# A change to a kernel

A Trainium2 kernel in Tile. Each change is traced through the code before it is run; then its result is given, and at the end why.

## The reference

~~~python
import math
import jax, jax.numpy as jnp
from jax import lax
import numpy as np
D_MODEL = 1024
BATCH = 1
SEQ = 1024
DEPTH = 1
PLE_DIM = 256
MIX_WIDTH = D_MODEL
POOL_WIDTH = MIX_WIDTH // 2
POOL_WINDOWS = (2, 4, 8, 16)
N_POOL_GROUPS = len(POOL_WINDOWS)
POOL_GROUP = POOL_WIDTH // N_POOL_GROUPS
HEAD_DIM = 64
ATTN_WIDTH = MIX_WIDTH - POOL_WIDTH
N_Q_HEADS = ATTN_WIDTH // HEAD_DIM
N_KV_HEADS = 2
GQA_GROUP = N_Q_HEADS // N_KV_HEADS
KV_WIDTH = N_KV_HEADS * HEAD_DIM
IN_WIDTH = POOL_WIDTH + ATTN_WIDTH + 2 * KV_WIDTH
WINDOW = 128
BLOCK = 128
D_FF = 4 * D_MODEL
LN_EPS = 1e-5
DEEPNORM_ALPHA = (2 * DEPTH) ** 0.25
DEEPNORM_BETA = (8 * DEPTH) ** -0.25
NEG_INF = -1e30
kernel_name = "hymba_pool_swa_deepnorm_layer"
def layer_norm(x, g, b):
    xf = x.astype(jnp.float32)
    mu = jnp.mean(xf, axis=-1, keepdims=True)
    xc = xf - mu
    var = jnp.mean(xc * xc, axis=-1, keepdims=True)
    y = xc * lax.rsqrt(var + LN_EPS) * g.astype(jnp.float32) + b.astype(jnp.float32)
    return y.astype(x.dtype)
def alibi_slopes(n_heads):
    h = jnp.arange(1, n_heads + 1, dtype=jnp.float32)
    return jnp.exp2(-8.0 * h / n_heads)
def pool_mixer(u, w_pool, pool_scale):
    B, S, _ = u.shape
    uf = u.astype(jnp.float32)
    cs = jnp.pad(jnp.cumsum(uf, axis=1), ((0, 0), (1, 0), (0, 0)))
    t = jnp.arange(S)
    outs = []
    for g, w in enumerate(POOL_WINDOWS):
        sl = slice(g * POOL_GROUP, (g + 1) * POOL_GROUP)
        c = cs[..., sl]
        lo = jnp.maximum(t + 1 - w, 0)
        win_sum = c[:, 1:] - c[:, lo]
        count = (t + 1 - lo).astype(jnp.float32)[None, :, None]
        outs.append(win_sum / count - uf[..., sl])
    d = jnp.stack(outs, axis=2).astype(u.dtype)
    y = jnp.einsum('bsgc,gcd->bsgd', d, w_pool).reshape(B, S, POOL_WIDTH)
    return y * pool_scale
def sliding_window_attention(q, k, v, sinks):
    B, S = q.shape[:2]
    nb = S // BLOCK
    qb = q.reshape(B, nb, BLOCK, N_KV_HEADS, GQA_GROUP, HEAD_DIM)
    def band(a):
        ab = a.reshape(B, nb, BLOCK, N_KV_HEADS, HEAD_DIM)
        prev = jnp.pad(ab, ((0, 0), (1, 0), (0, 0), (0, 0), (0, 0)))[:, :-1]
        return jnp.concatenate([prev, ab], axis=2)
    kb, vb = band(k), band(v)
    scale = 1.0 / math.sqrt(HEAD_DIM)
    scores = jnp.einsum('bnqkgd,bnjkd->bnkgqj', qb, kb).astype(jnp.float32) * scale
    qi = jnp.arange(BLOCK)
    kj = jnp.arange(2 * BLOCK)
    dist = (qi[:, None] + BLOCK - kj[None, :])
    in_band = (dist >= 0) & (dist < WINDOW)
    key_pos = jnp.arange(nb)[:, None] * BLOCK - BLOCK + kj[None, :]
    mask = in_band[None] & (key_pos >= 0)[:, None, :]
    slopes = alibi_slopes(N_Q_HEADS).reshape(N_KV_HEADS, GQA_GROUP)
    bias = -slopes[:, :, None, None] * dist.astype(jnp.float32)[None, None]
    scores = jnp.where(mask[None, :, None, None], scores + bias[None, None], NEG_INF)
    sink = sinks.astype(jnp.float32).reshape(1, 1, N_KV_HEADS, GQA_GROUP, 1, 1)
    m = jnp.maximum(jnp.max(scores, axis=-1, keepdims=True), sink)
    e = jnp.exp(scores - m)
    denom = jnp.sum(e, axis=-1, keepdims=True) + jnp.exp(sink - m)
    probs = (e / denom).astype(v.dtype)
    out = jnp.einsum('bnkgqj,bnjkd->bnqkgd', probs, vb)
    return out.reshape(B, S, ATTN_WIDTH)
def setup_inputs(seed: int = 0) -> dict:
    key = jax.random.key(seed)
    ks = jax.random.split(key, 16)
    f32 = jnp.float32
    def nrm(k, shape, std):
        return jax.random.normal(k, shape, f32) * std
    return {
        "x": nrm(ks[0], (BATCH, SEQ, D_MODEL), 1.0),
        "p": nrm(ks[1], (DEPTH, BATCH, SEQ, PLE_DIM), 1.0),
        "w_in": nrm(ks[2], (DEPTH, D_MODEL, IN_WIDTH), D_MODEL ** -0.5),
        "w_pool": nrm(ks[3], (DEPTH, N_POOL_GROUPS, POOL_GROUP, POOL_GROUP), POOL_GROUP ** -0.5),
        "pool_scale": 1.0 + nrm(ks[4], (DEPTH, POOL_WIDTH), 0.1),
        "attn_sinks": nrm(ks[5], (DEPTH, N_Q_HEADS), 0.5),
        "w_out": nrm(ks[6], (DEPTH, MIX_WIDTH, D_MODEL), MIX_WIDTH ** -0.5 * DEEPNORM_BETA),
        "ln1_g": 1.0 + nrm(ks[7], (DEPTH, D_MODEL), 0.05),
        "ln1_b": nrm(ks[8], (DEPTH, D_MODEL), 0.02),
        "w_ff1": nrm(ks[9], (DEPTH, D_MODEL, D_FF), D_MODEL ** -0.5),
        "w_ff2": nrm(ks[10], (DEPTH, D_FF, D_MODEL), D_FF ** -0.5 * DEEPNORM_BETA),
        "ln2_g": 1.0 + nrm(ks[11], (DEPTH, D_MODEL), 0.05),
        "ln2_b": nrm(ks[12], (DEPTH, D_MODEL), 0.02),
        "w_ple": nrm(ks[13], (DEPTH, PLE_DIM, D_MODEL), PLE_DIM ** -0.5),
        "w_ple_gate": nrm(ks[14], (DEPTH, D_MODEL, D_MODEL), D_MODEL ** -0.5),
        "b_ple_gate": nrm(ks[15], (DEPTH, D_MODEL), 0.02),
    }
def reference(x, p, w_in, w_pool, pool_scale, attn_sinks, w_out, ln1_g, ln1_b,
              w_ff1, w_ff2, ln2_g, ln2_b, w_ple, w_ple_gate, b_ple_gate):
    B, S, _ = x.shape
    h = x
    for i in range(DEPTH):
        z = h @ w_in[i]
        u_pool = z[..., :POOL_WIDTH]
        q = z[..., POOL_WIDTH:POOL_WIDTH + ATTN_WIDTH].reshape(B, S, N_Q_HEADS, HEAD_DIM)
        k = z[..., POOL_WIDTH + ATTN_WIDTH:POOL_WIDTH + ATTN_WIDTH + KV_WIDTH].reshape(B, S, N_KV_HEADS, HEAD_DIM)
        v = z[..., POOL_WIDTH + ATTN_WIDTH + KV_WIDTH:].reshape(B, S, N_KV_HEADS, HEAD_DIM)
        y_pool = pool_mixer(u_pool, w_pool[i], pool_scale[i])
        y_attn = sliding_window_attention(q, k, v, attn_sinks[i])
        mix = jnp.concatenate([y_pool, y_attn], axis=-1) @ w_out[i]
        h = layer_norm(DEEPNORM_ALPHA * h + mix, ln1_g[i], ln1_b[i])
        ff = jnp.square(jax.nn.relu(h @ w_ff1[i])) @ w_ff2[i]
        h = layer_norm(DEEPNORM_ALPHA * h + ff, ln2_g[i], ln2_b[i])
        gate = jax.nn.sigmoid(h @ w_ple_gate[i] + b_ple_gate[i])
        h = h + gate * (p[i] @ w_ple[i])
    return h
_drawn_inputs = setup_inputs
def setup_inputs(seed=0):
    import zlib
    import numpy as np
    out = dict(_drawn_inputs(seed))
    spreads = {}
    factors = {'attn_sinks': 8.0, 'ln1_b': 3.163, 'ln2_b': 3.22, 'b_ple_gate': 8.0}
    for name, (base, spread) in spreads.items():
        noise = np.random.default_rng([zlib.crc32(name.encode()), seed]).standard_normal(out[name].shape)
        drawn = base * np.exp(spread * noise) if base else spread * noise
        out[name] = __import__('jax').numpy.asarray(drawn.astype(out[name].dtype))
    for name, factor in factors.items():
        out[name] = (out[name] * factor).astype(out[name].dtype)
    return out
~~~

## The kernel

This version passes the check below.

~~~python
import concourse.bass as bass
import concourse.tile as tile
from concourse import mybir
from concourse.masks import make_identity
from concourse._compat import with_exitstack
from contextlib import ExitStack
F32 = mybir.dt.float32
F32R = mybir.dt.float32r
AF = mybir.ActivationFunctionType
ALU = mybir.AluOpType
P = 128
D = 1024
S = 1024
HALF = 512
NT = S // P
NK = D // P
DFF = 4096
NPAIR = DFF // P // 2
NQUAD = NPAIR // 2
NH = 8
HD = 64
LN_EPS = 1e-5
ALPHA = 2.0 ** 0.25
WINDOWS = (2, 4, 8, 16)
PAD = 16
SLOPES = [2.0 ** -(h + 1) for h in range(NH)]
FIRST = ((3, 0, 1), (0, 0, 2), (1, 0, 2), (2, 0, 2), (3, 1, 2), (0, 2, 4), (1, 2, 4), (3, 2, 4), (2, 2, 4), (0, 4, 8), (3, 4, 6), (1, 4, 8), (2, 4, 8), (3, 6, 8))
PRODUCTS = {
    1: (((0, 0, 1), (1, 1, 1)), ((0, 0, 1), (1, 1, 1)), ((0, 0, 1), (1, 1, 1))),
    2: (((1, 0, 1), (1, 1, 1)), ((0, 0, 1),), ((1, 0, 1), (1, 1, -1))),
    3: (((0, 0, 1),), ((0, 1, 1), (1, 1, -1)), ((0, 1, 1),)),
    4: (((1, 1, 1),), ((1, 0, 1), (0, 0, -1)), ((1, 0, 1),)),
    5: (((0, 0, 1), (0, 1, 1)), ((1, 1, 1),), ((0, 0, -1), (0, 1, 1))),
    6: (((1, 0, 1), (0, 0, -1)), ((0, 0, 1), (0, 1, 1)), ((1, 1, 1),)),
    7: (((0, 1, 1), (1, 1, -1)), ((1, 0, 1), (1, 1, 1)), ((0, 0, 1),)),
}
SEQUENCE = (1, 5, 4, 3, 7, 6, 2)
MERGE = {7: 4, 6: 3}
QORDER = (6, 7, 0, 1, 2, 3, 4, 5)
NKEEP = 2
STEPS = {
    "a11": ("11", "A", False),
    "s2": ("T2", "B", False),
    "s3": ("T3", "Y", False),
    "s1": ("T1", "Z", False),
    "a12": ("21", "A", True),
    "s4": ("22", "Z", True),
    "a22": ("T4", "Y", True),
}
BLOCK = {"a11": 0, "a12": 1, "a21": 2, "a22": 3}
NPRE = 8
PLAIN = 4
HALVES = (slice(0, HALF), slice(HALF, D))
NLAST = NPAIR - 4
AHEAD = 4
@with_exitstack
def layer(ctx, tc, xT, x, pT, w_in, w_pool, pscale, sinks, w_out, ln1, w1, w2, ln2, w_ple, w_gate, bgate, bias, rcount, out):
    nc = tc.nc
    PSUM = bass.MemoryType.PSUM
    cp = ctx.enter_context(tc.tile_pool(name="cp", bufs=1))
    sb = ctx.enter_context(tc.tile_pool(name="sb", bufs=1))
    uid = [0]
    def nm(s):
        uid[0] += 1
        return f"{s}_{uid[0]}"
    def big(shape, dt=F32R):
        return sb.tile(shape, dt, tag="c", bufs=6, name=nm("c"))
    def wt(shape, dt=F32R):
        return sb.tile(shape, dt, tag="w", bufs=2, name=nm("w"))
    def nat(shape, dt=F32):
        return sb.tile(shape, dt, tag="n", bufs=8, name=nm("n"))
    def stage(shape):
        return sb.tile(shape, F32, tag="st", bufs=2, name=nm("st"))
    def small(shape):
        return cp.tile(shape, F32, tag="sm", bufs=10, name=nm("sm"))
    def high(dst, src, scale=None):
        if scale is None:
            nc.scalar.copy(out=dst, in_=src)
        else:
            nc.scalar.mul(out=dst, in_=src, mul=scale)
    def low(eng, dst, src, hi):
        return eng.tensor_tensor(out=dst, in0=src, in1=hi.bitcast(F32), op=ALU.subtract)
    def load_split(dst_h, dst_l, src, shape, eng, st=None, queue=None):
        st = stage(shape) if st is None else st
        load = (queue or nc.sync).dma_start(out=st, in_=src)
        high(dst_h, st)
        low(eng, dst_l, st, dst_h)
        return load
    def mm3(o, ah, al, bh, bl, first, last, more=False):
        nc.tensor.matmul(o, ah, bh, start=first, stop=False, skip_group_check=more)
        nc.tensor.matmul(o, ah, bl, start=False, stop=False, skip_group_check=more)
        nc.tensor.matmul(o, al, bh, start=False, stop=last, skip_group_check=more)
    def add(o, a, b, op=ALU.add):
        nc.vector.tensor_tensor(out=o, in0=a, in1=b, op=op)
    ident = cp.tile([P, P], F32, name="ident")
    make_identity(nc, ident)
    mhalf = cp.tile([P, 1], F32, name="mhalf")
    nc.vector.memset(mhalf, -0.5)
    small([P, 16])
    cp.tile([P, 56], F32, name="pad0")
    nat([P, D])
    stage([P, D])
    wt([P, 2, NK, P])
    h_dram = [tc.dram_tile([P, D], F32, name=f"hd{n}") for n in range(NT)]
    t_dram = [tc.dram_tile([P, 4, 2 * P], F32, name=f"td{n}") for n in range(2 * NT)]
    s_dram = [tc.dram_tile([P, 2, HALF], F32, name=f"sd{q}") for q in range(NQUAD - NKEEP)]
    g_dram = {t: [tc.dram_tile([P, 2, HALF], F32, name=f"g{t}{i}") for i in range(2)] for t in ("T1", "T2", "T3", "T4")}
    f_dram = [tc.dram_tile([P, 2, 2, 2, HALF], F32, name=f"fd{q}") for q in range(NQUAD - NKEEP)]
    pa_ctx = ExitStack()
    pa = pa_ctx.enter_context(tc.tile_pool(name="pa", bufs=1))
    ps_ctx = ExitStack()
    ps = ps_ctx.enter_context(tc.tile_pool(name="ps", bufs=1, space=PSUM))
    def keep(shape, dt=F32R):
        return pa.tile(shape, dt, tag="k", bufs=3, name=nm("k"))
    def tmp(shape, dt=F32):
        return pa.tile(shape, dt, tag="tmp", bufs=1, name=nm("tmp"))
    def row(shape, dt=F32):
        return pa.tile(shape, dt, tag="h", bufs=6, name=nm("h"))
    wp = pa.tile([P, 2, 4, P], F32R, name="wp")
    tmp([P, 2, HALF])
    row([P, PAD + HALF])
    halo = pa.tile([P, 4, PAD], F32, name="halo")
    sink_sb = pa.tile([P, NH], F32, name="sink_sb")
    psc = pa.tile([P, 4], F32, name="psc")
    rc = pa.tile([P, PAD], F32, name="rc")
    nd = pa.tile([P, 2 * P], F32, name="nd")
    pa.tile([P, HALF], F32, tag="yl", bufs=1, name=nm("yl"))
    pa.tile([P, 64], F32, name="pad")
    keep([P, 2, 2, HALF])
    pa.tile([P, 2, 4, P], F32R, tag="pp", bufs=2, name=nm("pp"))
    def acc_ps():
        return ps.tile([P, HALF], F32, tag="mm", bufs=3, name=nm("mm"))
    def tr_ps():
        return ps.tile([P, 4, P], F32, tag="pt", bufs=2, name=nm("pt"))
    xs = [[big([P, 2, 4, HALF]) for _ in range(2)] for _ in range(2)]
    def load_x(t):
        for kp in range(4):
            d = xs[t][kp // 2][:, :, (kp % 2) * 2 : (kp % 2) * 2 + 2, :]
            load_split(d[:, 0], d[:, 1], xT[t, kp], None, nc.vector, nat([P, 2, HALF]))
    def z_mm(o, w, t, k):
        xk = xs[t][k // 4]
        mm3(o, w[:, 0, k, :], w[:, 1, k, :], xk[:, 0, k % 4, :], xk[:, 1, k % 4, :], k == 0, k == NK - 1)
    loads = []
    def z_tile(c, t, home=None):
        w = (home or wt)([P, 2, NK, P])
        loads.append(load_split(w[:, 0], w[:, 1], w_in[c], [P, NK, P], nc.vector))
        o = acc_ps()
        for k in range(NK):
            z_mm(o, w, t, k)
        return o
    def z_first():
        w = [wt([P, 2, NK, P]) for _ in range(2)] + [big([P, 2, NK, P])]
        raw = [stage([P, NK, P]) for _ in range(2)]
        xr = [nat([P, 2, HALF]) for _ in range(4)]
        raw.append(nat([P, NK, P]))
        def w_part(c, a, b):
            load_split(w[c][:, 0, a:b], w[c][:, 1, a:b], w_in[c, :, a:b], None, nc.vector, raw[c][:, a:b], nc.scalar if a == 0 else None)
        def x_part(a, b):
            d = xs[0][a // 4][:, :, a % 4 : a % 4 + b - a, :]
            load_split(d[:, 0], d[:, 1], xT[0, a // 2, :, a % 2 : a % 2 + b - a, :], None, nc.vector, xr[a // 2][:, a % 2 : a % 2 + b - a])
        for c, a, b in FIRST:
            if c < 3:
                w_part(c, a, b)
            else:
                x_part(a, b)
        os = [acc_ps() for _ in range(3)]
        for k in range(NK - 2):
            for c in range(3):
                z_mm(os[c], w[c], 0, k)
        for c in range(3):
            for k in range(NK - 2, NK):
                z_mm(os[c], w[c], 0, k)
        return os
    KH = [None] * 2
    def keys(t, o):
        KH[t] = keep([P, 2, 2, HALF])
        for g in range(2):
            r = slice(g * HD, (g + 1) * HD)
            high(KH[t][0:HD, 0, g, :], o[r, :])
            high(KH[t][HD:P, 0, g, :], o[r, :])
            low(nc.vector, KH[t][0:HD, 1, g, :], o[r, :], KH[t][0:HD, 0, g, :])
            low(nc.vector, KH[t][HD:P, 1, g, :], o[r, :], KH[t][HD:P, 0, g, :])
    VV = [None]
    def values(t, o):
        if t == 0:
            VV[0] = keep([P, NT, 2, 2, HD])
        vt = row([P, HALF])
        copied = nc.scalar.copy(out=vt, in_=o)
        pv = tr_ps()
        for b in range(4):
            nc.tensor.transpose(pv[:, b, :], vt[:, b * P : (b + 1) * P], ident)
        v4 = pv.rearrange("p b (g d) -> p b g d", g=2)
        dst = VV[0][:, 4 * t : 4 * t + 4]
        for g in range(2):
            high(dst[:, :, g, 0, :], v4[:, :, g, :])
            low(nc.vector, dst[:, :, g, 1, :], v4[:, :, g, :], dst[:, :, g, 0, :])
        return copied
    QQ = [[None] * 4 for _ in range(2)]
    def queries(t, half):
        for j in (2 * half, 2 * half + 1):
            o = first[2] if t == j == 0 else z_tile(2 + j, t, big if t == 0 and j == 1 else None)
            q = nat([P, 2, HALF], F32R)
            QQ[t][j] = q
            for i in range(2):
                r = slice(i * HD, (i + 1) * HD)
                sc = HD ** -0.5 / SLOPES[2 * j + i]
                high(q[0:HD, i, :], o[r, :], sc)
                nc.vector.scalar_tensor_tensor(
                    out=q[HD:P, i, :], in0=o[r, :], scalar=sc, in1=q[0:HD, i, :].bitcast(F32),
                    op0=ALU.mult, op1=ALU.subtract,
                )
    mixA = [None] * 2
    def attention(n):
        t, c = n // 4, (n % 4) * P
        yt = pa.tile([P, 4, P], F32, tag="y", bufs=2, name=nm("y"))
        lo = 0 if n else 1
        k0 = lo * P
        for g in range(2):
            e = pa.tile([P, 4, 2 * P + 1], F32, tag="e", bufs=2, name=nm("e"))
            st = small([P, 16])
            for j in range(2):
                s = ps.tile([P, 2, 2 * P], F32, tag="s", bufs=2, name=nm("s"))
                for i in range(2):
                    ql = QQ[t][2 * g + j][:, i, c : c + P]
                    if n % 4:
                        parts = [(slice(0, 2 * P), KH[t], c - P, 2 * P)]
                    elif n:
                        parts = [(slice(0, P), KH[t - 1], HALF - P, P), (slice(P, 2 * P), KH[t], c, P)]
                    else:
                        parts = [(slice(P, 2 * P), KH[t], c, P)]
                    for dst, kt, kk, kn in parts:
                        nc.tensor.matmul(s[:, i, dst], ql, kt[:, 0, g, kk : kk + kn], start=True, stop=False)
                        nc.tensor.matmul(s[:, i, dst], ql, kt[:, 1, g, kk : kk + kn], start=False, stop=True)
                for i in range(2):
                    h = 4 * g + 2 * j + i
                    nc.vector.tensor_tensor_reduce(
                        out=e[:, 2 * j + i, k0 : 2 * P], in0=s[:, i, k0 : 2 * P], in1=nd[:, k0 : 2 * P],
                        scale=-SLOPES[h], scalar=sink_sb[:, h : h + 1], op0=ALU.add, op1=ALU.min,
                        accum_out=st[:, 2 * j + i : 2 * j + i + 1],
                    )
            nc.gpsimd.tensor_copy(out=e[:, :, 2 * P], in_=sink_sb[:, 4 * g : 4 * g + 4])
            for i in range(4):
                nc.scalar.activation(
                    out=e[:, i, k0 : 2 * P + 1], in_=e[:, i, k0 : 2 * P + 1], func=AF.Exp,
                    bias=st[:, i : i + 1], scale=-1.0, accum_out=st[:, 8 + i : 9 + i],
                )
            nc.vector.reciprocal(out=st[:, 12:16], in_=st[:, 8:12])
            for i in range(4):
                nc.vector.tensor_scalar(
                    out=e[:, i, k0 : 2 * P], in0=e[:, i, k0 : 2 * P], scalar1=st[:, 12 + i : 13 + i], scalar2=None, op0=ALU.mult
                )
            av = ps.tile([P, HALF], F32, tag="av", bufs=1, name=nm("av"))
            for kb in range(lo, 2):
                pt = tr_ps()
                for i in range(4):
                    nc.tensor.transpose(pt[:, i, :], e[:, i, kb * P : (kb + 1) * P], ident)
                pp = pa.tile([P, 2, 4, P], F32R, tag="pp", bufs=2, name=nm("pp"))
                high(pp[:, 0], pt)
                low(nc.vector, pp[:, 1], pt, pp[:, 0])
                blk = n - 1 + kb
                nc.tensor.matmul(av, VV[0][:, blk, g], pp[:, 0], start=(kb == lo), stop=False)
                nc.tensor.matmul(av, VV[0][:, blk, g], pp[:, 1], start=False, stop=(kb == 1))
            yl = pa.tile([P, HALF], F32, tag="yl", bufs=1, name=nm("yl"))
            nc.scalar.copy(out=yl[0:HD], in_=av[HD:P, :])
            nc.vector.tensor_tensor(
                out=yt[g * HD : (g + 1) * HD].rearrange("p a b -> p (a b)"), in0=av[0:HD, :], in1=yl[0:HD], op=ALU.add
            )
        if n % 4 == 0:
            mixA[t] = big([P, 2, 4, HALF])
        m = mixA[t]
        high(m[:, 0, :, c : c + P], yt)
        low(nc.gpsimd, m[:, 1, :, c : c + P], yt, m[:, 0, :, c : c + P])
    mixP = [None] * 2
    nc.gpsimd.memset(halo, 0.0)
    steps = [(gi, t) for t in range(2) for gi in (3, 2, 1, 0)]
    ahead = []
    def pooling(n):
        for _ in range(n):
            while steps and len(ahead) < 2:
                gi, t = steps.pop(0)
                ahead.append((gi, t, z_tile(6 + gi, t)))
            pool_group(*ahead.pop(0))
    def pool_group(gi, t, o):
        win = WINDOWS[gi]
        u = row([P, PAD + HALF])
        nc.gpsimd.tensor_copy(out=u[:, 0:PAD], in_=halo[:, gi, :])
        nc.scalar.copy(out=u[:, PAD:], in_=o)
        if t == 0:
            nc.gpsimd.tensor_copy(out=halo[:, gi, :], in_=u[:, HALF : HALF + PAD])
        sums = [row([P, PAD + HALF]) for _ in range(2)]
        cur, a, side = 1, u, 0
        while cur < win:
            d0 = 2 * cur - 1
            b = sums[side]
            nc.gpsimd.tensor_tensor(out=b[:, d0:], in0=a[:, d0:], in1=a[:, d0 - cur : PAD + HALF - cur], op=ALU.add)
            a, side, cur = b, 1 - side, 2 * cur
        dd = sums[side][:, PAD:]
        nc.vector.scalar_tensor_tensor(
            out=dd, in0=a[:, PAD:], scalar=1.0 / win, in1=u[:, PAD:], op0=ALU.mult, op1=ALU.subtract
        )
        if t == 0:
            f = win - 1
            nc.gpsimd.tensor_tensor(out=dd[:, 0:f], in0=a[:, PAD : PAD + f], in1=rc[:, 0:f], op=ALU.mult)
            nc.gpsimd.tensor_tensor(out=dd[:, 0:f], in0=dd[:, 0:f], in1=u[:, PAD : PAD + f], op=ALU.subtract)
        dT = tmp([P, 2, HALF], F32R)
        high(dT[:, 0], dd)
        low(nc.vector, dT[:, 1], dd, dT[:, 0])
        y = acc_ps()
        mm3(y, wp[:, 0, gi, :], wp[:, 1, gi, :], dT[:, 0], dT[:, 1], True, True)
        if mixP[t] is None:
            mixP[t] = big([P, 2, 4, HALF])
        m = mixP[t]
        high(m[:, 0, gi, :], y, psc[:, gi : gi + 1])
        nc.vector.scalar_tensor_tensor(
            out=m[:, 1, gi, :], in0=y, scalar=psc[:, gi : gi + 1], in1=m[:, 0, gi, :].bitcast(F32),
            op0=ALU.mult, op1=ALU.subtract,
        )
    pz = tr_ps()
    for b in range(16):
        nc.tensor.transpose(pz[:, b % 4, :], ident, ident)
    first = z_first()
    keys(0, first[0])
    nc.sync.dma_start(out=sink_sb, in_=sinks.partition_broadcast(P))
    nc.vector.tensor_scalar(out=sink_sb, in0=sink_sb, scalar1=-1.0, scalar2=None, op0=ALU.mult)
    nc.sync.dma_start(out=psc, in_=pscale)
    nc.sync.dma_start(out=rc, in_=rcount.partition_broadcast(P))
    nc.sync.dma_start(out=nd, in_=bias)
    copied = values(0, first[1])
    hn = [None] * NT
    def layer_norm(y, gb, root=False):
        st = small([P, 2, 6])
        for i in range(2):
            nc.vector.bn_stats(out=st[:, i, :], in_=y[:, i * HALF : (i + 1) * HALF])
        mv = small([P, 8])
        nc.vector.bn_aggr(out=mv[:, 0:2], in_=st.rearrange("p a b -> p (a b)"))
        v, r0, e, r, m = (mv[:, i : i + 1] for i in range(2, 7))
        nc.vector.tensor_scalar(out=v, in0=mv[:, 1:2], scalar1=LN_EPS, scalar2=None, op0=ALU.add)
        if root:
            nc.vector.reciprocal(out=r0, in_=v)
            nc.scalar.activation(out=r0, in_=r0, func=AF.Sqrt)
        else:
            nc.gpsimd.tensor_tensor(out=r0, in0=v, in1=mhalf, op=ALU.pow)
        nc.vector.scalar_tensor_tensor(out=e, in0=r0, scalar=v, in1=r0, op0=ALU.mult, op1=ALU.mult)
        nc.vector.tensor_scalar(out=e, in0=e, scalar1=-0.5, scalar2=1.5, op0=ALU.mult, op1=ALU.add)
        nc.vector.tensor_tensor(out=r, in0=r0, in1=e, op=ALU.mult)
        nc.vector.tensor_scalar(out=m, in0=mv[:, 0:1], scalar1=-1.0, scalar2=None, op0=ALU.mult)
        nc.scalar.activation(out=y, in_=y, func=AF.Identity, bias=m, scale=1.0)
        nc.vector.scalar_tensor_tensor(out=y, in0=y, scalar=r, in1=gb[0], op0=ALU.mult, op1=ALU.mult)
        add(y, y, gb[1])
    def flip(y, b, t, d):
        b4 = b.rearrange("p (q k c) -> p q k c", q=4, k=NK)
        nc.vector.transpose(out=b4, in_=y.rearrange("p (k q r) -> p q k r", k=NK, q=4))
        nc.sync.dma_start(out=d, in_=b.rearrange("p (q e) -> p q e", q=4))
        for q in range(4):
            nc.sync.dma_start(
                out=t[32 * q : 32 * q + 32].rearrange("r (R e) -> r R e", R=4),
                in_=d[:, q].rearrange("(R r) e -> r R e", R=4),
            )
        return t.rearrange("p (R k c) -> p R k c", R=4, k=NK)
    def tr_av():
        return ps.tile([P, 4, P], F32, tag="av", bufs=1, name=nm("av"))
    def transposed(y, j, pt):
        for k in range(4):
            kt = 4 * j + k
            nc.tensor.transpose(pt[:, k, :], y[:, kt * P : (kt + 1) * P], ident)
        return pt
    def out_load(dst, dh, kk, st, eng):
        load_split(dst[:, 0], dst[:, 1], w_out[dh, kk], None, eng, st)
    def out_mm(o, n, k, w):
        m = (mixP if k < 4 else mixA)[n // 4]
        c = (n % 4) * P
        mm3(o, m[:, 0, k % 4, c : c + P], m[:, 1, k % 4, c : c + P], w[:, 0, k % 2, :], w[:, 1, k % 2, :], k == 0, k == NK - 1)
    def residual(n, dh, o):
        v = hn[n][:, dh * HALF : (dh + 1) * HALF]
        nc.vector.scalar_tensor_tensor(out=v, in0=v, scalar=ALPHA, in1=o, op0=ALU.mult, op1=ALU.add)
    def out_left(t, staging, eng, room=None):
        blocks = range(4 * t, 4 * t + 4)
        os = [acc_ps() for _ in range(3)]
        os.append(ps.tile([P, HALF], F32, tag="s", bufs=2, name=nm("s")))
        for k in range(NK):
            if k % 2 == 0:
                w = room[:, k // 2 - 2] if room is not None and k > 3 else wt([P, 2, 2, HALF])
                out_load(w, 0, k // 2, staging(), eng)
            for n in blocks:
                out_mm(os[n % 4], n, k, w)
        return os
    def residual_load(t):
        for n in range(4 * t, 4 * t + 4):
            hn[n] = nat([P, D])
            nc.sync.dma_start(out=hn[n], in_=x[n * P : (n + 1) * P, :])
    def residual_left(t, os):
        for n in range(4 * t, 4 * t + 4):
            residual(n, 0, os[n % 4])
    wo = []
    def out_right(n):
        o = acc_ps()
        for k in range(NK):
            out_mm(o, n, k, wo[k // 4][:, k // 2 % 2])
        residual(n, 1, o)
    queries(0, 0)
    load_x(1)
    with tc.issue_after(copied.ins):
        queries(0, 1)
    attention(0)
    queries(1, 0)
    attention(1)
    load_split(wp[:, 0], wp[:, 1], w_pool, [P, 4, P], nc.gpsimd)
    keys(1, z_tile(0, 1))
    attention(2)
    queries(1, 1)
    pooling(1)
    attention(3)
    values(1, z_tile(1, 1))
    pooling(1)
    attention(4)
    pooling(2)
    attention(5)
    pooling(2)
    attention(6)
    pooling(2)
    left = out_left(0, lambda: stage([P, 2, HALF]), nc.vector)
    with tc.issue_after(loads[-1].ins):
        residual_load(0)
    attention(7)
    residual_left(0, left)
    pa_ctx.close()
    p1 = ctx.enter_context(tc.tile_pool(name="p1", bufs=1, reuse_waits="tile"))
    def temp(shape=(P, HALF)):
        return p1.tile(list(shape), F32, tag="t", bufs=6, name=nm("t"))
    def part(shape=(P, 2, 4, P), dt=F32R):
        return p1.tile(list(shape), dt, tag="ws", bufs=6, name=nm("ws"))
    def wide(tag, shape, dt):
        return p1.tile(shape, dt, tag=tag, bufs=1, name=nm(tag))
    X = {}
    def block(name, i, c):
        return X[name][:, i, :, c * P : (c + 1) * P].bitcast(F32)
    def split_to(name, c, src, eng):
        cs = slice(c * P, (c + 1) * P)
        dh = X[name][:, 0, :, cs]
        high(dh, src)
        return low(eng, X[name][:, 1, :, cs], src, dh)
    def norm1(n):
        t, c = n // 4, n % 4
        layer_norm(hn[n], gb1)
        a = transposed(hn[n], 0, tr_ps())
        b = transposed(hn[n], 1, tr_av())
        nc.scalar.mul(out=hn[n], in_=hn[n], mul=ALPHA)
        nc.scalar.dma_start(out=h_dram[n], in_=hn[n])
        if t == 0:
            if c < 3:
                nc.scalar.copy(out=pre[:, 4 + c].rearrange("p (k t) -> p k t", k=4), in_=a)
            split_to("11", c, a, nc.vector)
            split_to("21", c, b, nc.vector)
        else:
            r12, t1, t2 = temp((P, 4, P)), temp((P, 4, P)), nat([P, 4, P])
            nc.scalar.copy(out=r12, in_=a)
            if c < 3:
                add(t1, a, pre[:, 4 + c].rearrange("p (k t) -> p k t", k=4), ALU.subtract)
            else:
                for i in range(2):
                    add(t1, t1 if i else a, block("11", i, c), ALU.subtract)
            add(t2, b, t1, ALU.subtract)
            split_to("22", c, b, nc.vector)
            add(r12, b, r12, ALU.subtract)
            split_to("T1", c, t1, nc.vector)
            split_to("T2", c, t2, nc.vector)
            diff[c] = t2, split_to("T3", c, r12, nc.vector)
    diff = {}
    def last_sum(c):
        t2 = diff[c][0]
        for i in range(2):
            add(t2, block("21", i, c), t2, ALU.add if i else ALU.subtract)
        split_to("T4", c, t2, nc.vector)
    lows = []
    def w_split(src):
        s = part()
        high(s[:, 0], src)
        lows.append(low(nc.vector, s[:, 1], src, s[:, 0]))
        return s
    def prod(o, s, name, more=False):
        xb = X[name]
        for k in range(4):
            mm3(o, s[:, 0, k, :], s[:, 1, k, :], xb[:, 0, k, :], xb[:, 1, k, :], k == 0 and not more, k == 3, more)
    def relu2(dst, src):
        nc.scalar.activation(out=dst, in_=src, func=AF.Relu)
        nc.scalar.activation(out=dst, in_=dst, func=AF.Square)
    def early(p):
        r = part(dt=F32) if p < 2 else wt([P, 2, 4, P], F32)
        nc.sync.dma_start(out=r, in_=w1[p, :, 0:2])
        s = [w_split(r[:, i]) for i in range(2)]
        o = acc_ps()
        prod(o, s[0], "11")
        nc.scalar.copy(out=pre[:, p], in_=o)
        def rest():
            prod(o, s[1], "21", True)
            v = temp()
            relu2(v, o)
            nc.gpsimd.dma_start(out=f_dram[p // 2][:, 0, 0, p % 2], in_=v)
        return rest
    for j in range(2):
        w = big([P, 2, 2, 2, HALF])
        for i in range(2):
            out_load(w[:, i], 1, 2 * j + i, stage([P, 2, HALF]), nc.vector)
        wo.append(w)
    gb1 = [stage([P, D]) for _ in range(2)]
    for j in range(2):
        nc.sync.dma_start(out=gb1[j], in_=ln1[j].partition_broadcast(P))
    for n in range(4):
        out_right(n)
    X["11"], X["21"] = (big([P, 2, 4, HALF]) for _ in range(2))
    pre = wide("pre", [P, NPRE, HALF], F32)
    os = out_left(1, lambda: nat([P, 2, HALF]), nc.vector, wide("x7", [P, 2, 2, 2, HALF], F32R))
    residual_load(1)
    for n in range(4):
        norm1(n)
    residual_left(1, os)
    for n in range(4, NT):
        out_right(n)
    X["22"] = wide("x7", [P, 2, 4, HALF], F32R)
    for name in ("T1", "T2", "T3", "T4"):
        X[name] = big([P, 2, 4, HALF])
    rest = early(0)
    for p in range(1, NPRE + 1):
        if p % 2 and p // 2 < 4:
            norm1(4 + p // 2)
        after = early(p) if p < NPRE else None
        rest()
        rest = after
    ps_ctx.close()
    pf = ctx.enter_context(tc.tile_pool(name="pf", bufs=1, space=PSUM, reuse_waits="tile"))
    def bank(shape=(P, HALF)):
        return pf.tile(list(shape), F32, tag="f", bufs=8, name=nm("f"))
    raws, sums = {}, {}
    def source(p, name):
        first = p >= NLAST and name in ("a11", "a12")
        if (p, first) not in raws:
            r = raws[p, first] = wt([P, 2 if first else 4, 4, P], F32)
            nc.sync.dma_start(out=r, in_=w1[p, :, 0:2] if first else w1[p])
        r = raws[p, first]
        if name in BLOCK:
            return r[:, BLOCK[name]]
        if name == "s2":
            sums[p] = stage([P, 2, 4, P])
            add(sums[p][:, 0], r[:, 2], r[:, 3])
            add(sums[p][:, 1], sums[p][:, 0], r[:, 0], ALU.subtract)
        elif name == "s3":
            add(r[:, 2], r[:, 0], r[:, 2], ALU.subtract)
            return r[:, 2]
        elif name == "s4":
            add(sums[p][:, 1], r[:, 1], sums[p][:, 1], ALU.subtract)
        return sums[p][:, 0 if name == "s1" else 1]
    FF = {}
    def hidden_block(p, m, n, make):
        key = (p // 2, m, n)
        if key not in FF:
            FF[key] = nat([P, 2, HALF])
        dst = FF[key][:, p % 2, :]
        make(dst)
        if p % 2 and p // 2 < NQUAD - NKEEP:
            nc.gpsimd.dma_start(out=f_dram[p // 2][:, m, n], in_=FF[key])
            if n == 1:
                made.append(key)
                if len(made) % 2 == 0:
                    late.append(lambda q=p // 2: hidden_sum(q))
    made, late, sums_a = [], [], {}
    def weight_sums(k):
        r = [part((P, 2, HALF), F32) for _ in range(2)]
        for i in range(2):
            nc.sync.dma_start(out=r[i], in_=w_gate[(4 * i + k) * P : (4 * i + k + 1) * P, :].rearrange("p (h c) -> p h c", h=2))
        add(r[0][:, 0], r[0][:, 1], r[0][:, 0], ALU.subtract)
        add(r[0][:, 1], r[1][:, 1], r[0][:, 1], ALU.subtract)
        add(r[1][:, 1], r[1][:, 1], r[0][:, 0], ALU.subtract)
        add(r[1][:, 0], r[1][:, 0], r[1][:, 1], ALU.subtract)
        for name, i, h in (("T1", 0, 0), ("T3", 0, 1), ("T2", 1, 1), ("T4", 1, 0)):
            nc.sync.dma_start(out=g_dram[name][k // 2][:, k % 2], in_=r[i][:, h])
    def hidden_sum(q):
        v = FF[q, 0, 1]
        add(v, v, FF[q, 1, 1])
        nc.gpsimd.dma_start(out=s_dram[q], in_=v)
    B, U = {}, {}
    def square_sum(u, o):
        def make(dst):
            add(dst, u, o)
            relu2(dst, dst)
        return make
    def square_sum_v(u, o):
        def make(dst):
            add(dst, u, o)
            nc.vector.scalar_tensor_tensor(out=dst, in0=dst, scalar=0.0, in1=dst, op0=ALU.max, op1=ALU.mult)
        return make
    def finish(p, name):
        if name == "a11":
            U[p, 1] = temp()
            nc.scalar.copy(out=U[p, 1], in_=B[p, "A"])
        elif name == "s2":
            U[p, 2] = temp()
            add(U[p, 2], pre[:, p] if p < NPRE else U[p, 1], B[p, "B"])
        elif name == "s3":
            U[p, 3] = temp()
            add(U[p, 3], U[p, 2], B[p, "Y"])
        elif name == "s1":
            hidden_block(p, 1, 1, square_sum(U[p, 3], B[p, "Z"]))
        elif name == "a12":
            hidden_block(p, 0, 0, lambda dst: relu2(dst, B[p, "A"]))
        elif name == "a22":
            hidden_block(p, 1, 0, square_sum(U[p, 2], B[p, "Y"]))
        else:
            hidden_block(p, 0, 1, square_sum_v(U[p, 2], B[p, "Z"]))
    firsts = ("a11", "a12")
    others = [name for name in STEPS if name not in firsts]
    order = []
    order += [(p, name) for p in range(2) for name in others[:-1]] + [(p, others[-1]) for p in range(2)]
    for p in range(2, NLAST):
        order += [(p, name) for name in STEPS if p >= NPRE or name not in firsts]
    for p in (NLAST, NLAST + 2):
        order += [(p + j, name) for name in firsts for j in range(2)]
    order += [(p, name) for p in (NLAST, NLAST + 1) for name in others]
    order += [(p, name) for name in others for p in (NLAST + 2, NLAST + 3)]
    def incoming(shape=(P, 2, HALF)):
        return part(shape, F32)
    units = [(i, q) for i in SEQUENCE for q in QORDER]
    blocks, operands = {}, {}
    def fetch(u):
        i, q = units[u]
        tb = PRODUCTS[i][1]
        first = begin[:, u] if u < 4 else incoming()
        nc.sync.dma_start(out=first, in_=w2[q, tb[0][0], tb[0][1]])
        blocks[u] = [first]
        if len(tb) == 2:
            src = w2[q, tb[1][0], tb[1][1]]
            if tb[1][2] == 1:
                nc.gpsimd.dma_start(out=first, in_=src, accum_op=ALU.add)
            else:
                second = incoming()
                nc.sync.dma_start(out=second, in_=src)
                blocks[u].append(second)
    def fetch_sum(u):
        i, q = units[u]
        if i == 2 and q < NQUAD - NKEEP:
            sums_a[u] = stage([P, 2, HALF])
            nc.sync.dma_start(out=sums_a[u], in_=s_dram[q])
    ready = {}
    for i in range(len(order) + AHEAD):
        if i == order.index((NLAST, "a11")):
            begin = wide("pre", [P, 4, 2, HALF], F32)
            for u in range(4):
                fetch(u)
        if i < len(order):
            with tc.issue_after((diff[3][1] if i == AHEAD else lows[-1]).ins):
                ready[i] = w_split(source(*order[i]))
        if i < AHEAD:
            continue
        p, name = order[i - AHEAD]
        xb, where, more = STEPS[name]
        if not more:
            B[p, where] = bank()
        prod(B[p, where], ready.pop(i - AHEAD), xb, more)
        if late and p % 2 == 0 and name == "s3":
            late.pop(0)()
        if 6 <= p < 10 and name == "s1":
            weight_sums(p - 6)
        finish(p, name)
        if i - AHEAD < 4:
            with tc.issue_after(diff[3][1].ins):
                last_sum(i - AHEAD)
    hidden = {}
    def hid(q, t, k):
        return hidden[q][:, k, t] if q in hidden else FF[q, k, t]
    SIGN = {1: ALU.add, -1: ALU.subtract}
    right = wide("x7", [P, 2, 2, 2, HALF], F32R)
    def split2(s, src):
        high(s[:, 0], src)
        lows.append(low(nc.vector, s[:, 1], src, s[:, 0]))
        return s
    def prepare(u):
        i, q = units[u]
        ta = PRODUCTS[i][0]
        a = hid(q, *ta[0][:2])
        if u in sums_a:
            a = sums_a.pop(u)
        elif len(ta) == 2:
            sa = stage([P, 2, HALF])
            add(sa, a, hid(q, *ta[1][:2]), SIGN[ta[1][2]])
            a = sa
        b = blocks[u]
        if len(b) == 2:
            add(b[0], b[0], b[1], ALU.subtract)
        operands[u] = split2(wt([P, 2, 2, HALF]), a), split2(right[:, u % 2], b[0])
    def multiply(u, banks):
        i, q = units[u]
        a, b = operands.pop(u)
        first, last, more = q == QORDER[0], q == QORDER[-1], i in MERGE
        for r in range(2):
            for c in range(4):
                cs = slice(c * P, (c + 1) * P)
                mm3(banks[c], a[:, 0, r, cs], a[:, 1, r, cs], b[:, 0, r, :], b[:, 1, r, :], first and r == 0 and not more, last and r == 1, more)
    acc = []
    def gather(i, c, bk):
        copies = {}
        for t, dh, sign in PRODUCTS[i][2]:
            n, cs = 4 * t + c, slice(dh * HALF, (dh + 1) * HALF)
            if n < len(acc):
                add(acc[n][:, cs], acc[n][:, cs], bk, SIGN[sign])
                continue
            if sign not in copies:
                copies[sign] = temp()
                high(copies[sign], bk, None if sign == 1 else -1.0)
            nc.gpsimd.dma_start(out=h_dram[n][:, cs], in_=copies[sign], accum_op=ALU.add)
    gates = {}
    def gate_load(j):
        if j == 0:
            gates["b"] = nat([P, D])
            nc.sync.dma_start(out=gates["b"], in_=bgate.partition_broadcast(P))
        w = gates[j] = big([P, 2, 2, D] if j > 3 else [P, 2, 4, HALF])
        if j > 3:
            for k in range(2):
                load_split(w[:, 0, k], w[:, 1, k], (w_ple, pT)[j - 4][k * P : (k + 1) * P, :], None, nc.vector, incoming((P, D)))
        else:
            for i in range(2):
                ks = slice(2 * i, 2 * i + 2)
                load_split(w[:, 0, ks], w[:, 1, ks], gate_rows(4 * (j % 2) + 2 * i, 2, HALVES[j // 2]), None, nc.vector, incoming())
    def gate_rows(k, n, cs):
        return w_gate[k * P : (k + n) * P, cs].rearrange("(k p) c -> p k c", p=P)
    flipped = {}
    def gate_flip(n):
        flipped[n] = flip(acc[n], nat([P, D]), nat([P, D]), t_dram[NT + n])
    def gate_in(n):
        h2 = [part((P, NK, P)) for _ in range(2)]
        dh, dl = (h.rearrange("p k (R c) -> p R k c", R=4) for h in h2)
        src = flipped.pop(n)
        high(dh, src)
        low(nc.vector, dl, src, dh)
        return h2
    def norm2(n):
        layer_norm(acc[n], gb2, n < 4)
    def residual_back(count):
        for n in range(len(acc), len(acc) + count):
            acc.append(nat([P, D]))
            nc.sync.dma_start(out=acc[n], in_=h_dram[n])
    prepare(0)
    banks_of, pending = {}, []
    for u, (i, q) in enumerate(units):
        k = QORDER.index(q)
        if u < NQUAD - NKEEP:
            hidden[u] = big([P, 2, 2, 2, HALF], F32)
            nc.sync.dma_start(out=hidden[u], in_=f_dram[u])
        if u == 4:
            quarter = wide("pre", [P, 4, D], F32)
            for n in range(4):
                acc.append(quarter[:, n])
                nc.sync.dma_start(out=acc[n], in_=h_dram[n])
        if i == 5 and k == 2:
            residual_back(2)
        if 4 <= u + 3 < len(units):
            fetch(u + 3)
        if u + 2 < len(units):
            fetch_sum(u + 2)
        if u + 1 < len(units):
            prepare(u + 1)
        if k == 0:
            banks_of[i] = banks_of[MERGE[i]] if i in MERGE else [bank() for _ in range(4)]
        if i == 2 and k == 7:
            h2s = [gate_in(0)]
            gate_flip(1)
        multiply(u, banks_of[i])
        if i != 2 or k >= 5:
            for _ in range(2 if i == 2 else 1):
                if pending:
                    with tc.issue_after(lows[-1].ins):
                        pending.pop(0)()
        if k == 7:
            pending += [lambda c=c, i=i: gather(i, c, banks_of[i][c]) for c in range(4)]
        if i == 6:
            if k == 0:
                gb2 = [incoming((P, D)) for _ in range(2)]
                for j in range(2):
                    nc.sync.dma_start(out=gb2[j], in_=ln2[j].partition_broadcast(P))
            if k in (3, 6):
                norm2(k // 3 - 1)
        if i == 2:
            if k in (1, 4):
                norm2(2 + k // 3)
            if k == 2:
                residual_back(2)
            if k >= 2:
                gate_load(k - 2)
            if k == 4:
                gate_flip(0)
    for piece in pending:
        piece()
    b3, wl, pTs = gates["b"], gates[4], gates[5]
    W = {"11": gates[0], "21": gates[1], "12": gates[2], "22": gates[3]}
    def ple(n, cs):
        o = bank()[:, 0 : cs.stop - cs.start]
        for k in range(2):
            pk = pTs[:, :, k, n * P : (n + 1) * P]
            mm3(o, pk[:, 0], pk[:, 1], wl[:, 0, k, cs], wl[:, 1, k, cs], k == 0, k == 1)
        return o
    def close(n, cs, sg, pl):
        nc.scalar.activation(out=sg, in_=sg, func=AF.Sigmoid)
        nc.vector.tensor_tensor(out=sg, in0=sg, in1=pl, op=ALU.mult)
        nc.vector.tensor_tensor(out=sg, in0=sg, in1=acc[n][:, cs], op=ALU.add)
        nc.sync.dma_start(out=out[n * P : (n + 1) * P, cs], in_=sg)
    def gate(h2, i):
        o = bank()
        for k in range(NK):
            w = W["12"[k // 4] + "12"[i]]
            mm3(o, h2[0][:, k, :], h2[1][:, k, :], w[:, 0, k % 4], w[:, 1, k % 4], k == 0, k == NK - 1)
        return o
    def plain(n):
        h2 = h2s[n]
        def result(i, gt, pl):
            sg = temp()
            add(sg, b3[:, HALVES[i]], gt)
            close(n, HALVES[i], sg, pl)
        if n == 0:
            gts = [gate(h2, i) for i in range(2)]
            for i in range(2):
                result(i, gts[i], ple(n, HALVES[i]))
        else:
            for i in (0, 1) if n < PLAIN - 1 else (1, 0):
                pl = ple(n, HALVES[i])
                result(i, gate(h2, i), pl)
    def split_k(name, ks, src):
        dst = W[name]
        if isinstance(dst, list):
            dst, ks = dst[ks.start // 2], slice(ks.start % 2, ks.start % 2 + ks.stop - ks.start)
        high(dst[:, 0, ks], src)
        low(nc.vector, dst[:, 1, ks], src, dst[:, 0, ks])
    def sum_load(name, i, st=None):
        r = incoming()
        nc.sync.dma_start(out=r, in_=g_dram[name][i])
        split_k(name, slice(2 * i, 2 * i + 2), r)
    def turned(f, i):
        return f[:, :, 4 * i : 4 * i + 4, :]
    def token_sums(n):
        f = [flipped.pop(n), flipped.pop(n + 1)]
        s = part((P, 2, HALF), F32).rearrange("p s (R k c) -> p s R k c", R=4, k=4)
        s1, s2, s3 = s[:, 0], s[:, 1], turned(f[1], 0)
        add(s1, turned(f[1], 0), turned(f[1], 1))
        add(s2, s1, turned(f[0], 0), ALU.subtract)
        add(s3, turned(f[0], 0), turned(f[1], 0), ALU.subtract)
        return f, s1, s2, s3
    def tokens(src):
        s = part()
        d = s.rearrange("p h k (R c) -> p h R k c", R=4)
        high(d[:, 0], src)
        low(nc.vector, d[:, 1], src, d[:, 0])
        return s
    def gate_prod(o, s, name, more=False, cs=slice(0, HALF)):
        o = o[:, 0 : cs.stop - cs.start]
        for k in range(4):
            w, j = (W[name], k) if not isinstance(W[name], list) else (W[name][k // 2], k % 2)
            mm3(o, s[:, 0, k, :], s[:, 1, k, :], w[:, 0, j, cs], w[:, 1, j, cs], k == 0 and not more, k == 3, more)
    def pair(n):
        f, s1, s2, s3 = sums_of.pop(n)
        left, right_ = HALVES
        parts = 2 if n == NT - 2 else 1
        pieces = [slice(i * HALF // parts, (i + 1) * HALF // parts) for i in range(parts)]
        a = tokens(turned(f[0], 0))
        b = tokens(s2)
        A, u, ur, u4 = bank(), temp(), temp(), temp()
        gate_prod(A, a, "11")
        nc.scalar.copy(out=u, in_=A)
        c = tokens(s1)
        Bk = bank()
        gate_prod(Bk, b, "T2")
        add(u, u, Bk)
        add(ur, u, b3[:, right_])
        add(u, u, b3[:, left])
        d = tokens(turned(f[0], 1))
        add(s2, turned(f[0], 1), s2, ALU.subtract)
        Z = bank()
        gate_prod(Z, c, "T1")
        add(u4, ur, Z)
        if n == PLAIN:
            W["T3"] = big([P, 2, 4, HALF])
            for i in range(2):
                sum_load("T3", i)
        e = tokens(s3)
        p11 = ple(n, left)
        gate_prod(A, d, "21", True)
        v = temp()
        add(v, b3[:, left], A)
        close(n, left, v, p11)
        if n == PLAIN:
            W["T4"] = wide("pre", [P, 2, 4, HALF], F32R)
            for i in range(2):
                sum_load("T4", i)
        g = tokens(s2)
        Y = [bank() for _ in pieces]
        for y, cs in zip(Y, pieces):
            gate_prod(y, e, "T3", False, cs)
        p22 = ple(n + 1, right_)
        for y, cs in zip(Y, pieces):
            add(u4[:, cs], u4[:, cs], y[:, 0 : cs.stop - cs.start])
        close(n + 1, right_, u4, p22)
        h = tokens(turned(f[1], 1))
        p12 = ple(n, right_)
        gate_prod(Z, g, "22", True)
        add(ur, ur, Z)
        close(n, right_, ur, p12)
        for y, cs in zip(Y, pieces):
            p21 = ple(n + 1, cs) if cs.stop < HALF or n < NT - 2 else None
            gate_prod(y, h, "T4", True, cs)
            add(u[:, cs], u[:, cs], y[:, 0 : cs.stop - cs.start])
            close(n + 1, cs, u[:, cs], p21 if p21 is not None else ple(n + 1, cs))
    sums_of = {}
    for n in range(4, NT):
        norm2(n)
    for n in range(PLAIN):
        if n + 1 < PLAIN:
            h2s.append(gate_in(n + 1))
        if n + 2 < NT:
            gate_flip(n + 2)
        plain(n)
        if n == 2:
            W["T2"] = [wt([P, 2, 2, HALF]) for _ in range(2)]
            W["T1"] = wide("x7", [P, 2, 4, HALF], F32R)
            for name in ("T2", "T1"):
                for i in range(2):
                    sum_load(name, i)
    sums_of[PLAIN] = token_sums(PLAIN)
    for n in range(PLAIN, NT, 2):
        if n + 2 < NT:
            for i in range(2):
                gate_flip(n + 2 + i)
        pair(n)
        if n + 2 < NT:
            sums_of[n + 2] = token_sums(n + 2)
_NAMES = ["xT", "x", "pT", "w_in", "w_pool", "pscale", "sinks", "w_out", "ln1", "w1", "w2", "ln2", "w_ple", "w_gate", "bgate", "bias", "rcount"]
def _layout(x, p, w_in, w_pool, pool_scale, attn_sinks, w_out, ln1_g, ln1_b, w_ff1, w_ff2, ln2_g, ln2_b, w_ple, w_ple_gate, b_ple_gate):
    import numpy as np
    x, p, w_in, w_pool, w_out, w_ff1, w_ff2, w_ple, w_ple_gate = (np.asarray(a) for a in (x, p, w_in, w_pool, w_out, w_ff1, w_ff2, w_ple, w_ple_gate))
    xT = x[0].T.reshape(4, 2, P, 2, HALF).transpose(3, 0, 2, 1, 4)
    win = w_in[0].reshape(NK, P, 10, P).transpose(2, 1, 0, 3)[[8, 9, 4, 5, 6, 7, 0, 1, 2, 3]]
    wpool = w_pool[0].transpose(1, 0, 2)
    psc = np.asarray(pool_scale)[0].reshape(4, P).T
    rows = np.concatenate([np.arange(512)] + [512 + h * HD + np.arange(HD) for i in range(4) for h in (i, 4 + i)])
    wo = w_out[0][rows].reshape(4, 2, P, 2, HALF).transpose(3, 0, 2, 1, 4)
    w1 = w_ff1[0].reshape(2, 4, P, NPAIR, 2, P).transpose(3, 2, 4, 0, 1, 5).reshape(NPAIR, P, 4, 4, P)
    w2 = w_ff2[0].reshape(NQUAD, 2, 2, P, 2, HALF).transpose(0, 2, 4, 3, 1, 5)
    dist = np.arange(P)[:, None] + P - np.arange(2 * P)[None, :]
    band = (dist >= 0) & (dist < P)
    bias = np.where(band, -dist, -1e33).astype(np.float32)
    rcount = (1.0 / np.arange(1, PAD + 1)).astype(np.float32)
    return {
        "xT": xT, "x": x[0], "pT": p[0, 0].T, "w_in": win, "w_pool": wpool, "pscale": psc, "sinks": np.asarray(attn_sinks)[0],
        "w_out": wo, "ln1": np.stack([np.asarray(ln1_g)[0], np.asarray(ln1_b)[0]]), "w1": w1, "w2": w2,
        "ln2": np.stack([np.asarray(ln2_g)[0], np.asarray(ln2_b)[0]]), "w_ple": w_ple[0], "w_gate": w_ple_gate[0],
        "bgate": np.asarray(b_ple_gate)[0], "bias": bias, "rcount": rcount,
    }
def kernel(**inputs):
    import numpy as np
    import concourse.bacc as bacc
    from concourse.bass_utils import run_bass_kernel_spmd
    nc = bacc.Bacc("TRN2", target_bir_lowering=False, num_devices=1, dynamic_dma_scratch_size=1024)
    arrays, args = {}, []
    laid = _layout(**inputs)
    for name in _NAMES:
        a = np.ascontiguousarray(laid[name])
        arrays[f"in_{name}"] = a
        args.append(nc.dram_tensor(f"in_{name}", a.shape, mybir.dt.from_np(a.dtype), kind="ExternalInput").ap())
    out = nc.dram_tensor("out_0", (S, D), F32, kind="ExternalOutput").ap()
    with tile.TileContext(nc, schedule_with_timeline_sim=True) as tc:
        layer(tc, *args, out)
    r = run_bass_kernel_spmd(nc, [arrays], core_ids=[0])
    return r.results[0]["out_0"].reshape(1, S, D)
~~~

## The check

Each version is built for the chip and then run in the instruction-level simulator with its race detector on. The run must end, and the outputs must be finite and agree with the reference within bounds. A version can fail by a data race, a semaphore race, a deadlock, NaN or inf, wrong values, a read of memory that it has not written, or a refusal by the build. The simulator fills memory that was never written with NaN and refuses most reads of bytes that still belong to an earlier tile. Tile gives a tile its slot at its first write; tiles of one tag take their slots in the order in which the code first writes them, while other ready work may be reordered; a deadlock over slots is found when the kernel is built.

## Change 1, to the kernel above

~~~diff
--- before.py
+++ after.py
@@ -350,9 +350,9 @@
     def flip(y, b, t, d):
         b4 = b.rearrange("p (q k c) -> p q k c", q=4, k=NK)
         nc.vector.transpose(out=b4, in_=y.rearrange("p (k q r) -> p q k r", k=NK, q=4))
-        nc.sync.dma_start(out=d, in_=b.rearrange("p (q e) -> p q e", q=4))
+        nc.gpsimd.dma_start(out=d, in_=b.rearrange("p (q e) -> p q e", q=4))
         for q in range(4):
-            nc.sync.dma_start(
+            nc.gpsimd.dma_start(
                 out=t[32 * q : 32 * q + 32].rearrange("r (R e) -> r R e", R=4),
                 in_=d[:, q].rearrange("(R r) e -> r R e", R=4),
             )
@@ -563,10 +563,12 @@
                 if len(made) % 2 == 0:
                     late.append(lambda q=p // 2: hidden_sum(q))
     made, late, sums_a = [], [], {}
-    def weight_sums(k):
+    def weight_rows(k):
         r = [part((P, 2, HALF), F32) for _ in range(2)]
         for i in range(2):
             nc.sync.dma_start(out=r[i], in_=w_gate[(4 * i + k) * P : (4 * i + k + 1) * P, :].rearrange("p (h c) -> p h c", h=2))
+        return r
+    def weight_sums(k, r):
         add(r[0][:, 0], r[0][:, 1], r[0][:, 0], ALU.subtract)
         add(r[0][:, 1], r[1][:, 1], r[0][:, 1], ALU.subtract)
         add(r[1][:, 1], r[1][:, 1], r[0][:, 0], ALU.subtract)
@@ -655,10 +657,12 @@
         if not more:
             B[p, where] = bank()
         prod(B[p, where], ready.pop(i - AHEAD), xb, more)
-        if late and p % 2 == 0 and name == "s3":
+        if late and p % 2 == 0 and name == "s4":
             late.pop(0)()
-        if 6 <= p < 10 and name == "s1":
-            weight_sums(p - 6)
+        if 6 <= p < 10 and name == "s2":
+            rows = weight_rows(p - 6)
+        if 6 <= p < 10 and name == "a22":
+            weight_sums(p - 6, rows)
         finish(p, name)
         if i - AHEAD < 4:
             with tc.issue_after(diff[3][1].ins):
~~~

### Trace

1. The hunks, in order.
 - `flip`: the store to `d` (a `t_dram` tile) and the four read-backs into `t` move from `nc.sync` to `nc.gpsimd`. Shapes, indices and nat tiles stay.
 - `weight_sums` is split. `weight_rows(k)` allocates two `part` tiles (tag "ws", 6 slots) and loads `w_gate` on `nc.sync`. `weight_sums(k, r)` keeps the four adds and the four stores to `g_dram`.
 - `late.pop(0)()` moves from name "s3" to "s4". It touches `FF[q,0,1]`, `FF[q,1,1]` (tag "n", 8 slots) and `s_dram`.
 - `weight_rows` is called at "s2" and `weight_sums` at "a22", for p 6 to 9; earlier both ran at "s1".

2. Legality of `flip` on the gpsimd queue. All operands are F32: `b` and `t` come from `nat([P, D])` and `t_dram` is F32, so there is no cast. Neither a transpose flag nor PSUM is used; the 32x32 transposition is `nc.vector.transpose`. The Trainium skill's DMA page reserves the plain DMA transpose for the SP/ACT queues and lets plain copies run from GpSimd, so these five DMAs are legal there. The partition of `t[32*q : 32*q+32]` is dim 0, with `R` and `e` inside the row. The source `d[:, q]` with "(R r) e -> r R e" is on the DRAM side, where stepping rows in a later dim is allowed.

3. Do the read-backs see the store? Each of the four reads `d[:, q]` of all 128 rows that the store wrote. Queue order alone would not be enough: the DMA page says that a later DMA may read before an earlier one on the same queue has landed. `d` is a `tc.dram_tile`, so the write-then-read pair is tracked and receives a completion wait, whichever engine issues it. The kernel already relies on tracked DRAM tiles with gpsimd writers: `f_dram` is written on gpsimd and read on sync, and `h_dram[n][:,cs]` receives gpsimd accumulates. `gate_in` and `token_sums` read `t` through the tile, so they wait for all four. Closed.

4. Can the gpsimd queue with `dynamic_dma_scratch_size=1024` take them? A read-back has 32 x 4 runs of 256 floats, which is 128 descriptors a side, or 8 per engine over k = 16 (outer dim 32). The store has 128 runs of 4096 bytes if merged, or 512 runs of 1024 bytes if not, which is 32 per engine plus completion. If 1024 is bytes per partition of a ring over 16 partitions with 16-byte descriptors, a ring holds 1024 descriptors, 64 per engine. Even the unmerged store fits. How the builder treats several outstanding DMAs on this ring is not printed, so a small risk remains. Existing gpsimd DMAs have 128 rows each.

5. Could the gpsimd stream deadlock? It also carries the `gather` accumulates and the `pow` of `layer_norm`. `flip` needs `acc[n]` normalised and two nat slots. `norm2(n)` for n of 4 and more uses gpsimd `pow`, and all those calls are written before the plain loop's flips. `gate_flip(0)` at i == 2, k == 4 follows `norm2(0)` of i == 6. Every `norm2(n)` is earlier in the code than its flip, so no reverse edge arises from it.

6. `order` around the `weight_rows` calls. `NLAST` is 12. For p = 6, 7 the names are s2, s3, s1, s4, a22; for p = 8, 9 they are a11, s2, s3, s1, a12, s4, a22. Within each p, s2 precedes a22, and p = 6..9 lie in `range(2, NLAST)` one after another. So `rows` is bound before each use and is never overwritten with a pending set. `k` runs over 0..3 in both calls; `g_dram[name][k // 2][:, k % 2]` is still filled four times per name. The arithmetic of the sums is unchanged, and the adds wait for the loads through the tiles.

7. Slots of "ws" now that rows live longer. At loop index i, `w_split` has made `ready[i]`; `ready[i-4..i]` are 5 tiles. `prod(i-4)` frees one, leaving 4, and the rows take 2: 6 of 6. Next trip, `w_split(i+1)` needs a seventh. Formerly the rows were freed by their own sums, written before it. Now, for p = 6, the rows stay until a22, four trips later; for p = 8, five. Is that a deadlock?

8. What frees a slot for `w_split(i+1)`: `prod(i-3)`, written just after it in the same trip. Does `prod(i-3)` depend on `w_split(i+1)`? Its operands are `ready[i-3]`, X, and a bank of tag "f". Banks are freed by `finish` of earlier steps, which uses temps, nat tiles and earlier banks. None takes a "ws" slot. `prod` is on TensorE, while `tc.issue_after(lows[-1].ins)` adds edges only to the vector work of the new `w_split`, after an earlier low. So `prod(i-3)` is ready work that can pass the blocked writer. The look-ahead shrinks from 5 to 4 splits; no cycle forms.

9. The middle trip and handover. With (6,a22) at m, loop index m+4 does `prod(m)` and then `weight_sums(0, rows)`. Index m+5 makes `w_split(m+5)`, runs `prod(m+1)` for (7,s2), and requests rows for k = 1. These need four ready tiles plus two, hence the old rows must be gone. The old rows end with four adds and four sync stores, none needing "ws". At p = 9 the a22 call releases the last rows before any `incoming()` of the unit phase; the first four fetches use `begin`.

10. The raw weights: `source` uses tags "w" and "st", whose releases are reads by earlier `w_split`s. Those need only older `prod`s by step 8, so the chain always goes backwards in index.

11. The moved `late.pop`. Entries appear after `finish` of s4 for odd p with p // 2 below 6: q = 0..5. Pops come at p = 2, 4, 6, 8, 10, 12 with s4, six for six; (12, s4) exists in `order`. At p = 0, s4, `late` is empty. Every `s_dram[q]` is written before `fetch_sum` reads it at i == 2.

12. Nat pressure. By (q+1, s4), new tiles `FF[q+1,1,1]` and, for later quads, `FF[q+1,0,0]` are written while `FF[q,0,1]` and `FF[q,1,1]` wait. Near the end, `FF[6,0,0]`, `FF[7,0,0]` and `FF[6,1,1]` plus the two of q = 5 make 5 of 8 before the pop; the pop precedes `finish` of s4. Later, FF 6 and FF 7 need all 8, after q = 5 is gone. `hidden_sum` itself allocates nothing, and its in-place add is ordered after the `f_dram` store that reads the tile.

13. Weighing. No fault was found. The riskiest new accesses are the long-held rows in the six "ws" slots, closed by `prod(B[p, where], ready.pop(i - AHEAD), xb, more)`, which needs no new "ws" slot; next are the flip DMAs on the small software ring, closed by counts but not by a printed ring rule. A residual chance lies with a slot deadlock or a build refusal. The forecast is a pass.

Verdict before the run: it passes the check (chance of passing: 86 in 100).

### Result

The version passed the check.

## Why change 1 passed

A near version produced NaN or inf:

~~~text
NonfiniteError: sd4_103 has 131072 nan elements, 100%
~~~

From that version to this one:

~~~diff
--- before.py
+++ after.py
@@ -658,5 +658,5 @@
             B[p, where] = bank()
         prod(B[p, where], ready.pop(i - AHEAD), xb, more)
-        if late and p % 2 == 0 and name == "a12":
+        if late and p % 2 == 0 and name == "s4":
             late.pop(0)()
         if 6 <= p < 10 and name == "s2":
~~~

The change could most easily have broken in how many trips run `late.pop(0)()`. `hidden_sum(q)` is queued once each for q = 0 to 5, when p = 1, 3, 5, 7, 9, 11 finish "s4", and each call is the only writer of `s_dram[q]`. The line `if late and p % 2 == 0 and name == "s4":` keeps it right: "s4" is in `others`, so every p has it, and p = 2, 4, 6, 8, 10, 12 pop all six. `fetch_sum` later reads all six at i == 2.

The near version tests "a12". That name is in `firsts`, and `order` drops it for p < `NPRE`. So "a12" exists on even p only at 8, 10, 12 and 14: four pops, q = 0 to 3. `s_dram[4]` and `s_dram[5]` are never stored. The message names exactly the first missing one, `sd4`, with 131072 = 128 × 2 × 512 elements, the whole tile, NaN at 100%.

The rule comes from the code (one write per queued closure) and from the simulator's NaN fill of unwritten memory. The other moved pieces also hold: `weight_rows` at "s2" precedes `weight_sums` at "a22" for every p from 6 to 9.

On a chip. No chip run of this version is shown, and a pass in the simulator leaves that open.

The trace in hindsight. The forecast was right. Step 11 decided it: six entries, six pops on even p at "s4", each `s_dram[q]` written before `fetch_sum`. That is the property the near version lost. 

Step 4 rested on a guess about the ring ("If 1024 is bytes per partition"). The pass shows the build and the simulator accept the gpsimd `flip` DMAs, though not that this reading of the ring size is right. The pass also settles the slot doubt of steps 7 to 9: holding the rows for four or five trips in six "ws" slots makes no deadlock. Step 3 took the ordering of DRAM tiles from Tile's tracking, and the race detector raised nothing against it.

To carry over. When deferred work is popped at a named step, enumerate the real order list and check that the name occurs often enough after each entry is queued, since a step skipped for some iterations leaves the last entries unrun and their DRAM tiles unwritten.
